# A change to a kernel

A Trainium2 kernel in raw Bass. Each change is traced through the code before it is run; then its result is given, and at the end why.

## The inputs

From the reference program:

~~~python
D_MODEL = 1024
BATCH = 1
SEQ = 256
DEPTH = 1
HEAD_DIM = 64
GRID_W = 64
NA_HEADS = 8
NA_KH = 8
NA_KW = 16
DIL_CONFIGS = ((128, 1), (512, 4), (2048, 16))
DIL_HEADS_PER_GROUP = 4
DIL_HEADS = DIL_HEADS_PER_GROUP * len(DIL_CONFIGS)
DIL_QBLOCK = 64
ROT_DIM = HEAD_DIM // 4
ROPE_THETA = 500000.0
D_FF = -(-8 * D_MODEL // (3 * 256)) * 256
EPS = 1e-6
NEG_INF = -1e30
WA = NA_HEADS * HEAD_DIM
WB = DIL_HEADS * HEAD_DIM
WB_OUT = DIL_HEADS_PER_GROUP * HEAD_DIM
W_IN = 3 * WA + 3 * WB + 2 * D_MODEL
f32 = jnp.float32
DEPTH_2 = 2
D_FF_2 = 2816
CONV_K = 4
SSM_EXPAND = 2
SSM_INNER = SSM_EXPAND * D_MODEL
SSM_HEAD_DIM = 64
SSM_HEADS = SSM_INNER // SSM_HEAD_DIM
SSM_GROUPS = 4
SSM_STATE = 128
SSM_CONV_DIM = SSM_INNER + 2 * SSM_GROUPS * SSM_STATE
SSM_CHUNK = 128
DN_HEADS = 8
DN_HEAD_K = 128
DN_HEAD_V = 128
DN_K_DIM = DN_HEADS * DN_HEAD_K
DN_V_DIM = DN_HEADS * DN_HEAD_V
DN_CONV_DIM = 2 * DN_K_DIM + DN_V_DIM
DN_CHUNK = 64
IN_DIM = sum(IN_SPLIT_SIZES)
def setup_inputs(seed=0):
    out = dict(first_inputs(seed))
    for name, value in second_inputs(seed + 1).items():
        if name != "x":
            out[name + "_2"] = value
    return out
def setup_inputs(seed=0):
    import zlib
    import numpy as np
    out = dict(_drawn_inputs(seed))
    spreads = {}
    factors = {'g_norm1': 8.0,
     'b_gate': 8.0,
     'g_qa': 8.0,
     'g_ka': 8.0,
     'g_qb': 8.0,
     'g_kb': 8.0,
     'rpb': 8.0,
     'ffn1_norm_2': 4.05,
     'ssm_conv_b_2': 3.076,
     'ssm_norm_2': 19.801,
     'dn_norm_2': 30.022,
     'ffn2_norm_2': 5.681,
     'final_norm_2': 8.712,
     'g_norm2': 3.449}
    for name, (base, spread) in spreads.items():
        noise = np.random.default_rng([zlib.crc32(name.encode()), seed]).standard_normal(out[name].shape)
        drawn = base * np.exp(spread * noise) if base else spread * noise
        out[name] = __import__('jax').numpy.asarray(drawn.astype(out[name].dtype))
    for name, factor in factors.items():
        out[name] = (out[name] * factor).astype(out[name].dtype)
    return out
~~~

## The kernel

This version passes the check below. Parts that the changes do not touch are left out, as marked.

~~~python
import concourse.bass as bass
from concourse import mybir
from contextlib import ExitStack
import numpy as np
F32 = mybir.dt.float32
F32R = mybir.dt.float32r
ACT = mybir.ActivationFunctionType
ALU = mybir.AluOpType
AX = mybir.AxisListType
P = 128
S = 256
D = 1024
KT = D // P
HD = 64
# ... lines 15 to 23 left out
NA_HEADS, DIL_SLOTS, DIL_GROUPS = 8, 4, 3
# ... lines 25 to 27 left out
XBC_TILES, QKV_TILES, ZS_TILES, ZD_TILES = 24, 24, 16, 8
CONV_TILES = XBC_TILES + QKV_TILES
# ... lines 30 to 35 left out
PANEL = 2048
RING = 3
PARTS = 2
ROUND = 6
ADA_FIRST, ADA_PANELS = 8, 24
# ... lines 41 to 43 left out
FFN_PANELS = 3 * HID_PAIRS
# ... lines 45 to 47 left out
Q_LAYERS = Q_FFN0 + FFN_PANELS
L_CONV = CONV_TILES // 2
L_ZS, L_ZD, L_GATES = ZS_TILES // 2, ZD_TILES // 2, KT
L_WIDE = L_CONV + L_ZS + L_ZD + L_GATES
L_PROJ, L_WOUT = 12, 4
LQ_FFN1 = 0
LQ_WIDE = LQ_FFN1 + FFN_PANELS
LQ_PROJ = LQ_WIDE + L_WIDE
# ... lines 56 to 64 left out
    at, out = 0, {}
# ... lines 66 to 74 left out
LEVELS = 5
UNITS_DN = 4 * LEVELS
TURNS_DN = 4 + UNITS_DN
# ... lines 78 to 83 left out
PLAIN = range(20, 26)
# ... lines 85 to 89 left out
CONSTS, CONSTS_N = columns([("ident", P), ("cum128", P), ("floor128", P), ("halves", 2), ("ident2", HD), ("pairs", HD),
                            ("levels", LEVELS * HD), ("select", 3 * P)])
ROPES, ROPES_N = columns([("swap", P), ("cos", S), ("sin", S), ("dil", DIL_GROUPS * 2 * S)])
DVE_B1, DVE_LAYER = 256, 512
def build_program(nc, w_stream, ada_stream, x_tok, final_row, pack1, pack2, consts, ropes, na_bias, out_tok):
    with ExitStack() as ctx:
        def sb(name, shape):
            return ctx.enter_context(nc.sbuf_tensor(name, shape, F32))
        def sem(name):
            return ctx.enter_context(nc.semaphore(name))
        ARENA_N = CONV_TILES * S + 10752
        ARENA = sb("ARENA", [P, ARENA_N])
# ... lines 102 to 104 left out
        ring = sb("ring", [P, RING, PANEL])
        H = sb("H", [P, 2, D])
        SQ = sb("SQ", [P, KT * S])
        U = SQ[:, :].rearrange("p (t n) -> p t n", t=KT)
        OUT = SQ[:, :].rearrange("p (t n) -> p t n", t=2)
        def sb_part(name, shape):
            return ctx.enter_context(nc.sbuf_tensor(name, shape, F32R))
        HI, LO = sb_part("HI", [P, PARTS, PANEL]), sb_part("LO", [P, PARTS, PANEL])
        UH, UL = sb_part("UH", [P, KT, S]), sb_part("UL", [P, KT, S])
# ... lines 114 to 117 left out
        CON = sb("CON", [P, CONSTS_N])
# ... lines 119 to 125 left out
        XPAD = sb("XPAD", [P, 2, 2, S + 3])
# ... lines 127 to 139 left out
        BIAS = region(2 * NA_HEADS * S).rearrange("p (m e t n) -> p m e t n", e=2, t=2, n=S)
        ROP = region(ROPES_N)
        SC_AT = taken[0]
        SC = region(2 * 1536).rearrange("p (b n) -> p b n", b=2)
# ... lines 144 to 154 left out
        ADA1 = ARENA[:, 0:ADA_FIRST * PANEL].rearrange("p (b n) -> p b n", b=ADA_FIRST)
# ... lines 156 to 160 left out
        GS = sb("GS", [P, 24])
# ... lines 162 to 205 left out
        bank_pair = [ctx.enter_context(nc.psum_tensor(f"banks{i}", [P, 1024], F32))[:, :].rearrange("p (b n) -> p b n", b=2)
                     for i in range(4)]
        bank = [bank_pair[i // 2][:, i % 2, :] for i in range(8)]
        BLOCKS = [(b, w, j) for j in range(2) for b, w in ((0, 0), (1, 0), (0, 1), (1, 1))]
        def part64(i):
            return slice(HD * i, HD * i + HD)
        def at_block(group, j):
            return slice(P * group + HD * j, P * group + HD * j + HD)
        def inverses(g):
            return TI[:, g, :].rearrange("p (b n) -> p b n", b=2)[:, :, 0:P]
        def inverse_block(b, w, j, g):
            return TI[part64(b ^ w), g, 2 * P * b + HD * j:2 * P * b + HD * j + HD]
        def matrix_block(b, w, j, g):
            return TI[part64(b ^ w), g, 2 * P * b + P + HD * j:2 * P * b + P + HD * j + HD]
        def turned_block(b, w, j, g):
            return TT[part64(b), g, at_block(b ^ w, j)]
# ... lines 222 to 230 stand in the diff
        gu_done, hid_product, hid_turned, hidh_ready = (
# ... lines 232 to 234 left out
        down_done = sem("down_done")
# ... lines 236 to 241 stand in the diff
        out_stored = sem("out_stored")
# ... lines 243 to 245 left out
        rms_ready, nrstd_ready, diag_ready, turned_done, u_ready = (
            sem("rms_ready"), sem("nrstd_ready"), sem("diag_ready"), sem("turned_done"), sem("u_ready"))
        wide_free = sem("wide_free")
# ... lines 249 to 283 left out
        first_ready, turn_done, turn_ready = sem("first_ready"), sem("turn_done"), sem("turn_ready")
        inv_u_done, inv_u_ready, inv_v_done, inv_ready = (
# ... lines 286 to 293 left out
        def con(name):
            return CON[:, CONSTS[name][0]:CONSTS[name][1]]
# ... lines 296 to 301 left out
        def tiles(x, t):
            return x.rearrange("p (t n) -> p t n", t=t)
# ... lines 304 to 309 left out
        FILL_B1_NORM1, FILL_B1_MERGE, FILL_B1_NORM2, FILL_LAYER = 0, 1, 2, 3
        FIRST_BANKS, TURN_BANKS, TURN_BANKS_WOUT = (3, 0, 1, 2), (6, 0, 1, 2), (2, 3, 0, 1)
        DOWNS_B1, DOWNS_LAYER = 2 + 3, 3 + 2 + 3
        block = ctx.enter_context(nc.Block())
        @block.sync
# ... lines 315 to 327 stand in the diff
                    load(r * RING + s, s)
            sp.dma_start(FINAL, final_row).then_inc(final_loaded, 16)
            for j in range(4):
                b, t = j // 2, j % 2
                cols = slice(b * 512, b * 512 + 512)
                sp.wait_ge(out_ready, j + 1)
                sp.dma_start(out_tok[:, t, cols], OUT[:, t, cols]).then_inc(out_stored, 16)
            sp.wait_ge(out_stored, 64)
# ... lines 336 to 349 stand in the diff
                pool.wait_ge(hi_ready, 2 * (q + 1 + panels))
                nc.gpsimd.tensor_tensor(LO[:, q % PARTS, :], ring[:, q % RING, :], HI[:, q % PARTS, :].bitcast(F32),
                                        ALU.subtract).then_inc(lo_ready, 2)
            def split_half(q, h, panels):
                pool.wait_ge(lo_ready, 2 * (q + panels) + h)
                pool.wait_ge(hi_ready, 2 * (q + panels) + h + 1)
                at = slice(h * PANEL // 2, (h + 1) * PANEL // 2)
                nc.gpsimd.tensor_tensor(LO[:, q % PARTS, at], ring[:, q % RING, at], HI[:, q % PARTS, at].bitcast(F32),
                                        ALU.subtract).then_inc(lo_ready, 1)
            split(Q_FFN0 + 1)
            for l in range(LAYERS):
                pool.wait_ge(ul_ready, KT * (FILL_LAYER + 4 * l))
# ... lines 362 to 376 left out
                for g in range(GROUPS):
                    pool.wait_ge(xdt_ready, 8 * l + g + 1)
                    nc.gpsimd.tensor_tensor(tiles(XEND[:, g * 512:(g + 1) * 512], 8),
                                            tiles(XDT[:, 0, g * 512:(g + 1) * 512], 8),
                                            spread(END_A[:, 8 * g:8 * g + 8], HD), ALU.mult).then_inc(xend_ready, 1)
                for i in range(ROW_BUFFERS, 16):
                    pool.wait_ge(seg_ready, 16 * l + i - ROW_BUFFERS + 1)
                    if i - ROW_BUFFERS >= 8:
                        pool.wait_ge(row_exp_ready, 8 * l + i - ROW_BUFFERS - 7)
# ... lines 386 to 396 stand in the diff
                at = slice(h * PANEL // 2, (h + 1) * PANEL // 2)
                return tiles(HI[:, q % PARTS, at], 2), tiles(LO[:, q % PARTS, at], 2)
# ... lines 399 to 403 left out
            def both(parts, f):
                return f(parts[0]), f(parts[1])
            def u_parts(k):
                return UH[:, k, :], UL[:, k, :]
            def turn_rows(n, p, to):
# ... lines 409 to 414 left out
                mm.then_inc(turned_done, 1)
            def scaled_turns(d, banks):
                pe.wait_ge(diag_ready, d + 1)
                for p in range(KT // 2):
                    for e in range(2):
                        for t in range(2):
                            k = 2 * p + e
                            mm = nc.tensor.matmul(bank[banks[p]][:, e * S + t * P:e * S + (t + 1) * P],
                                                  H[:, t, k * P:(k + 1) * P], DIAG[:, t, :], start=True, stop=True)
                    mm.then_inc(turned_done, 1)
            def rows_product(out, left, right, at, start, stop):
                (lh, ll), (rh, rl) = left, right
# ... lines 427 to 433 stand in the diff
                    both_k = [(k, e) for k in (2 * pair, 2 * pair + 1) for e in range(2)]
                    def part(left, k, e, right, start, stop):
# ... lines 436 to 441 stand in the diff
                        part(low, k, e, UH, start=False, stop=False)
                    pe.wait_ge(ul_ready, KT * fill + 2 * pair + 2)
                    for k, e in both_k:
                        mm = part(high, k, e, UL, start=False, stop=(k == KT - 1))
                return mm
            def wide(w, q, rounds, par, fill=None):
                if fill is not None:
                    src = both(panel(q, rounds), lambda x: tiles(x, KT))
                    pe.wait_ge(wide_free, w + 1)
                    both_tiles((bank[4 + par],), src, fill).then_inc(panel_used, 2)
# ... lines 452 to 459 stand in the diff
                    mm = product(bank[4 + par][:, e * S:(e + 1) * S], both(src, lambda x: x[:, k, e * P:(e + 1) * P]),
                                 u_parts(k), start=(k == 0), stop=(k == KT - 1))
                if e == 1:
                    mm.then_inc(panel_used, 2)
            def plain_half(w, q, rounds, par, e):
                if e == 0:
                    pe.wait_ge(panel_loaded[q % RING], 16 * (q // RING + 1) + 16 * (ROUND // RING) * rounds)
                    pe.wait_ge(wide_free, w + 1)
                src = tiles(ring[:, q % RING, :], KT)
# ... lines 469 to 471 left out
                mm.then_inc(*((panel_used, 2) if e == 0 else (lo_ready, 2)))
# ... lines 473 to 477 left out
                return nc.tensor.matmul(out, column.to_broadcast([P, P]), con("ident"), start=True, stop=True)
            def ffn(f, q0, rounds, fill, turns=None):
# ... lines 480 to 518 left out
                def down(i, q, rr, par, first=False, turning=None):
                    pe.wait_ge(hidden_ready, done + i + 1)
                    for e in range(2):
# ... lines 522 to 529 left out
                        mm.then_inc(panel_used, 1)
                        if e == 0 and turning is not None:
                            turn_hidden(*turning)
                def last_down(i, q, rr, par):
                    pe.wait_ge(hidden_ready, done + i + 1)
                    halves = [half_panel(q, e, rr) for e in range(2)]
                    for b in range(2):
                        for t in range(2):
# ... lines 538 to 541 left out
                            mm.then_inc(*((down_done, 1) if 2 * b + t < 3 else (panel_used, 2)))
# ... lines 543 to 550 left out
                gate_up(10, q0 + 29, rounds, 4)
                down(9, q0 + 31, rounds, 1, turning=(10, 0))
# ... lines 553 to 559 stand in the diff
                    src = tiles(ADA2[:, n % 2, :], KT)
                if n == ADA_FIRST:
                    pe.wait_ge(ada_taken, 1)
                for k in range(KT):
                    group = slice(k % 4 * 32, k % 4 * 32 + 32)
                    mm = nc.tensor.matmul(bank[6][group, 0:S], CPAD[:, k, 31 - n:63 - n], src[:, k, :],
# ... lines 566 to 568 left out
            def ada_columns(batch):
                pe.wait_ge(ada_taken, batch + 1)
                for e in range(2):
                    mm = nc.tensor.matmul(bank[7 - batch][:, 256 + 32 * e:288 + 32 * e], ADA_SUM[:, e * P:(e + 1) * P],
                                          FOLD, start=True, stop=True)
# ... lines 574 to 584 stand in the diff
                pe.wait_ge(hsq_ready, pr + 1)
# ... lines 586 to 591 left out
                                          SQ[:, sq:sq + S], start=(s == 0), stop=(s == (1 if first else 2)))
# ... lines 593 to 598 stand in the diff
                    pe.wait_ge(scored, NA_UNITS)
# ... lines 600 to 616 left out
            def b1_half(q, e):
# ... lines 618 to 620 left out
                src = both(panel(q), lambda x: tiles(x, KT))
# ... lines 622 to 631 left out
            def turn(u):
                if u < NA_UNITS:
                    pe.wait_ge(scaled_ready, u + 1)
                    src, at = SC[:, u % 2, :], (0, S)
                else:
                    d, g = (u - NA_UNITS) // DIL_GROUPS, (u - NA_UNITS) % DIL_GROUPS
                    pe.wait_ge(scaled_ready, NA_UNITS + d + 1)
                    src, at = SC[:, d % 2, :], (g * S, (DIL_GROUPS + g) * S)
# ... lines 640 to 682 left out
            def gate_rows(i, at):
# ... lines 684 to 686 left out
                    pe.wait_ge(gate_rows_ready, 2)
# ... lines 688 to 694 stand in the diff
                head_sums(q - 1)
                ada_rows(ADA_FIRST + q)
# ... lines 697 to 699 left out
            ada_rows(ADA_FIRST + 5)
# ... lines 701 to 758 left out
            for i in range(2):
                src = both(panel(Q_PROJ1 + i), lambda x: tiles(x, 4))
# ... lines 761 to 767 left out
            src = both(panel(Q_PROJ1 + 2), lambda x: tiles(x, 2))
# ... lines 769 to 794 left out
            with pe.Fori(0, LAYERS) as l:
                rounds = l * L_ROUNDS
                fill = FILL_LAYER + 4 * l
                w0 = WIDE0 + L_WIDE * l
# ... lines 799 to 846 left out
                    mm = nc.tensor.transpose(bank[7][:, g * P:(g + 1) * P], CONV[:, B_TILE + g, 0:P], con("ident"))
# ... lines 848 to 898 left out
                        mm = nc.tensor.matmul(bank[banks[g]][:, 0:S], con("ident")[own, 32 * g + c:32 * g + c + 1].to_broadcast([32, P]),
                                              rows[own, :], start=True, stop=True)
# ... lines 901 to 911 left out
                def qk_spread(c):
                    pe.wait_ge(qkr_ready, 2 * l + c // 2 + 1)
                    if c:
                        pe.wait_ge(qk_ready, 4 * l + c)
# ... lines 916 to 924 stand in the diff
                        group_sum((j - 3) // 2)
# ... lines 926 to 969 left out
                def first_turn(g):
# ... lines 971 to 977 left out
                    else:
                        pe.wait_ge(turn_ready, TURNS_DN * l + g - 1)
# ... lines 980 to 984 left out
                    for b, w, j in BLOCKS:
                        e = 2 * w + j
                        mm = nc.tensor.matmul(to[part64(b ^ w), b, P + HD * j:P + HD * j + HD], con("ident")[part64(b), part64(b)],
                                              MT[part64(b), g, e * P + HD * b:e * P + HD * b + HD], start=True, stop=True)
                    for w in range(2):
                        for j in range(2):
                            e = 2 * w + j
# ... lines 992 to 1031 stand in the diff
                                              con("ident")[part64(b ^ w), part64(b ^ w)], start=True, stop=True)
                    mm.then_inc(turn_done, 1)
                def last_u(g):
                    if g == 0:
                        pe.wait_ge(inv_ready, UNITS_DN * (l + 1) - 3)
                        pe.wait_ge(inv_u_ready, UNITS_DN * (l + 1))
                    elif g == 1:
                        pe.wait_ge(inv_ready, UNITS_DN * (l + 1))
# ... lines 1040 to 1047 left out
                def last_v(g):
                    pe.wait_ge(last_u_ready, 4 * l + g + 1)
                    if g < 2:
                        pe.wait_ge(turn_ready, TURNS_DN * (l + 1))
# ... lines 1052 to 1115 left out
                for g in range(4):
# ... lines 1117 to 1128 stand in the diff
                last_u(1)
# ... lines 1130 to 1166 left out
                for c in range(4):
# ... lines 1168 to 1173 left out
                    for half in range(2):
                        src = both(panel(Q_LAYERS + LQ_PROJ + 3 * c + half, rounds), lambda x: tiles(x, KT))
# ... lines 1176 to 1185 left out
                    src = both(panel(Q_LAYERS + LQ_PROJ + 3 * c + 2, rounds), lambda x: tiles(x, KT))
# ... lines 1187 to 1195 left out
        def _(act):
# ... lines 1197 to 1200 left out
            def split_half(q, h, rounds=0):
                act.wait_ge(panel_loaded[q % RING], 16 * (q // RING + 1) + 16 * (ROUND // RING) * rounds)
                if q >= PARTS:
                    act.wait_ge(panel_used, 2 * (q - PARTS + ROUND * rounds) + h + 1)
                at = slice(h * PANEL // 2, (h + 1) * PANEL // 2)
                nc.scalar.activation(HI[:, q % PARTS, at], ring[:, q % RING, at], ACT.Copy).then_inc(hi_ready, 1)
            def split(q, rounds=0):
                split_half(q, 0, rounds)
                split_half(q, 1, rounds)
            def fill_high(counter, before):
                for k in range(KT // 2):
                    act.wait_ge(counter, before(k))
                    nc.scalar.activation(UH[:, 2 * k:2 * k + 2, :], U[:, 2 * k:2 * k + 2, :],
                                         ACT.Copy).then_inc(uh_ready, 2)
# ... lines 1215 to 1295 left out
            load_root()
# ... lines 1297 to 1305 stand in the diff
                                     scale=1.0 / HD).then_inc(hrms_ready, 1)
            def panel_out(q):
                split(q + PARTS)
                kind, i = B1_ORDER[q]
                act.wait_ge(panel_used, 2 * (q + 1))
                if kind == "value":
                    nc.scalar.activation(VT[:, :, i * S:(i + 1) * S], tiles(bank[4 + q % 2][:, :], 2),
                                         ACT.Copy).then_inc(wide_free, 1)
# ... lines 1314 to 1317 left out
                nc.scalar.activation(PROJ[:, at:at + 2, :], tiles(bank[4 + q % 2][:, :], 2), ACT.Copy).then_inc(wide_free, 1)
                if kind == "head":
                    act.wait_ge(wide_free, q + 3)
# ... lines 1321 to 1404 left out
            with act.Fori(0, LAYERS) as l:
                used0 = Q_LAYERS + L_PANELS * l
                rounds = L_ROUNDS * l
                fill = FILL_LAYER + 4 * l
                def ahead(q):
                    split(Q_LAYERS + q + PARTS, rounds)
# ... lines 1411 to 1493 left out
                                         CONV[:, 4 * g:4 * g + 4, :], ACT.Square).then_inc(ysq_ready, 1)
# ... lines 1495 to 1504 stand in the diff
                        act.wait_ge(yg_ready, 8 * l + j - 1)
                    nc.scalar.activation(tiles(ZT[:, j % 2, :], 2), tiles(bank[4 + j % 2][:, :], 2),
                                         ACT.Silu).then_inc(wide_free, 1)
                    if j < SCAN_CONV // 2:
                        for i in range(2):
                            conv_silu(L_CONV - SCAN_CONV + 2 * j + i)
# ... lines 1511 to 1522 left out
                def late_gate(j):
                    q = LQ_WIDE + L_CONV + L_ZS + j
                    ahead(q)
                    act.wait_ge(panel_used, 2 * (used0 + q + 1))
# ... lines 1527 to 1542 left out
                def first_turned(g):
                    act.wait_ge(turn_done, TURNS_DN * l + g + 1)
                    pair = bank_pair[1 if g % 2 == 0 else 3]
# ... lines 1546 to 1655 left out
        def _(dve):
# ... lines 1657 to 1677 left out
            def split_half(q, h, rounds=0):
                dve.wait_ge(hi_ready, 2 * (q + ROUND * rounds) + h + 1)
                at = slice(h * PANEL // 2, (h + 1) * PANEL // 2)
                nc.vector.tensor_tensor(LO[:, q % PARTS, at], ring[:, q % RING, at], HI[:, q % PARTS, at].bitcast(F32),
                                        ALU.subtract).then_inc(lo_ready, 1)
            def split(q, rounds=0):
                dve.wait_ge(hi_ready, 2 * (q + 1 + ROUND * rounds))
                nc.vector.tensor_tensor(LO[:, q % PARTS, :], ring[:, q % RING, :], HI[:, q % PARTS, :].bitcast(F32),
                                        ALU.subtract).then_inc(lo_ready, 2)
# ... lines 1687 to 1700 left out
                    ins = nc.vector.tensor_scalar(DIAG[:, t, :], con("ident"), NRSTD[:, t:t + 1], None, ALU.mult)
# ... lines 1702 to 1718 left out
            def scaled_fill(n, fill, gain, shift=None, banks=TURN_BANKS):
                for p in range(KT // 2):
                    dve.wait_ge(turned_done, 4 * n + p + 1)
                    for e in range(2):
                        k = 2 * p + e
                        nc.vector.tensor_scalar(U[:, k, :], bank[banks[p]][:, e * S:(e + 1) * S], gain[:, k:k + 1],
                                                None if shift is None else shift[:, k:k + 1], ALU.mult,
                                                *(() if shift is None else (ALU.add,))).then_inc(u_ready, 1)
                    if p:
                        fill_low(fill, p - 1)
                fill_low(fill, KT // 2 - 1)
# ... lines 1730 to 1777 left out
            def residual(j, src, scale):
                b, t = j // 2, j % 2
                cols = slice(b * 512, b * 512 + 512)
                if isinstance(scale, float):
                    nc.vector.scalar_tensor_tensor(H[:, t, cols], src, scale, H[:, t, cols],
                                                   ALU.mult, ALU.add).then_inc(residual_ready, 1)
                    return
                need(step(nc.vector.tensor_tensor(RTMP[:, j % 2, :], src, scale[:, cols], ALU.mult)))
                nc.vector.tensor_tensor(H[:, t, cols], H[:, t, cols], RTMP[:, j % 2, :], ALU.add).then_inc(residual_ready, 1)
# ... lines 1787 to 1789 left out
            def ada_take(batch):
                dve.wait_ge(ada_rows_done, (ADA_FIRST, ADA_PANELS)[batch])
                nc.vector.tensor_copy(ADA_SUM[:, :], bank[6][:, 0:S]).then_inc(ada_taken, 1)
            def ada_copy(batch):
                dve.wait_ge(ada_done, batch + 1)
                n = (slice(0, ADA_FIRST), slice(ADA_FIRST, ADA_PANELS))[batch]
                nc.vector.tensor_tensor(mods[:, :, n], tiles(bank[7 - batch][:, 256:320], 2)[:, :, n], b_ada[:, :, n],
                                        ALU.add).then_inc(ada_copied, 1)
# ... lines 1798 to 1818 stand in the diff
                nc.vector.reciprocal(HROOT[:, :], HROOT[:, :]).then_inc(hrstd_ready, 1)
            gains = [GS[:, 16:17]] * 2 + [pk1("g_ka")] * 2 + [GS[:, 17:18]] * 3 + [pk1("g_kb")] * 3
            def head_norm(pr):
                dve.wait_ge(hspread_done, pr // 2 + 1)
                x = PROJ[:, 2 * pr:2 * pr + 2, :]
                nc.vector.scalar_tensor_tensor(x, x, gains[pr], bank_pair[pr % 2][:, :, 0:S],
                                               ALU.mult, ALU.mult).then_inc(hnorm_ready, 1)
            def rotate(pr):
# ... lines 1827 to 1831 left out
                nc.vector.tensor_tensor(x, x, tiles(SQ[:, pr % 4 * 512:pr % 4 * 512 + 512], 2), ALU.add).then_inc(heads_ready, 1)
# ... lines 1833 to 1840 left out
            def na_score(n):
# ... lines 1842 to 1846 left out
                for e in range(2):
                    add = nc.vector.tensor_tensor(SC[:, n % 2, e * S:(e + 1) * S], bank[e][:, 0:S],
# ... lines 1849 to 1852 left out
            def dil_score(d, g):
# ... lines 1854 to 1857 left out
                for e in range(2):
                    at = (e * DIL_GROUPS + g) * S
                    add = nc.vector.tensor_tensor(SC[:, d % 2, at:at + S], bank[e][:, 0:S],
# ... lines 1861 to 1969 left out
            with dve.Fori(0, LAYERS) as l:
# ... lines 1971 to 1974 left out
                fill = FILL_LAYER + 4 * l
                def ahead(q):
                    split(Q_LAYERS + q + PARTS, rounds)
# ... lines 1978 to 2016 left out
                def convolve(j, b):
                    steps = 16 + 192 * l + 8 * j
                    dve.wait_ge(wide_free, WIDE0 + L_WIDE * l + j + 3)
                    for tap in (3, 2, 1, 0):
                        for e2 in range(2):
                            acc, src = conv_out[:, j, e2 * S:(e2 + 1) * S], XPAD[:, b, e2, tap:tap + S]
# ... lines 2023 to 2029 left out
                def convolve_tile(j, b, e2):
# ... lines 2031 to 2033 left out
                    for n, tap in enumerate((2, 1, 0)):
                        src, wt = XPAD[:, b, e2, tap:tap + S], w3[:, j, 4 * e2 + tap:4 * e2 + tap + 1]
# ... lines 2036 to 2072 left out
                def scan_out(m):
# ... lines 2074 to 2076 left out
                    for e2 in range(4):
                        x_ = CONV[:, 4 * g + e2, tok]
                        ins = nc.vector.scalar_tensor_tensor(x_, x_, pk2("ssm_d", 4 * g + e2),
                                                             bank[2 + m % 2][:, e2 * P:(e2 + 1) * P], ALU.mult, ALU.add)
                    ins.then_inc(y_taken, 1)
                for i in range(16):
                    mix(i)
                    if i % 2 == 0 and i >= 2:
                        scan_out(i // 2 - 1)
# ... lines 2086 to 2095 stand in the diff
                    rms = GRMS[:, GROUP_SLOT[g], :]
                    need(step(nc.vector.reciprocal(rms, rms)))
# ... lines 2098 to 2110 left out
                def qk_norm(c):
                    dve.wait_ge(qkb_done, 4 * l + c + 1)
                    for g in range(4):
# ... lines 2114 to 2124 stand in the diff
                    nc.vector.tensor_tensor(x_, x_, tiles(ZT[:, j % 2, :], 2), ALU.mult).then_inc(yg_ready, 1)
# ... lines 2126 to 2168 left out
                def inverse_masked(n):
                    dve.wait_ge(inv_u_done, UNITS_DN * l + n + 1)
                    if n >= 2:
                        dve.wait_ge(inv_v_done, UNITS_DN * l + n - 1)
                    v = n // 4
                    mask = con("levels")[:, v * HD:(v + 1) * HD]
                    nc.vector.tensor_tensor(UB[:, n % 2, 0:2 * P].rearrange("p (r j n) -> p r j n", r=2, j=2),
                                            bank_pair[0][:, :, 0:P].rearrange("p r (j n) -> p r j n", j=2),
                                            mask.unsqueeze(1).unsqueeze(1).to_broadcast([P, 2, 2, HD]),
                                            ALU.mult).then_inc(inv_u_ready, 1)
                def inverse_update(n):
                    g = n % 4
                    dve.wait_ge(inv_v_done, UNITS_DN * l + n + 1)
                    if n >= 4:
# ... lines 2183 to 2189 stand in the diff
                                            spread(BETA[:, g // 2, 4 * (g % 2):4 * (g % 2) + 4], P), ALU.mult).then_inc(vn_ready, 1)
                def right_side(b):
                    dve.wait_ge(ks_done, 2 * l + b + 1)
                    for e in range(4):
                        at = slice(e * P, (e + 1) * P)
# ... lines 2195 to 2349 left out
    for at in (0, HD):
# ... lines 2351 to 2374 left out
    at = np.where(seen, row_off * (2 * NA_KW - 1) + col_off, flat.shape[1] - 1)
# ... lines 2376 to 2430 left out
~~~

## The check

Each version is built for the chip and then run in the instruction-level simulator with its race detector on. The run must end, and the outputs must be finite and agree with the reference within bounds. A version can fail by a data race, a semaphore race, a deadlock, NaN or inf, wrong values, a read of memory that it has not written, or a refusal by the build. The simulator fills memory that was never written with NaN and refuses most reads of bytes that still belong to an earlier tile.

## Change 1, to the kernel above

~~~diff
--- before.py
+++ after.py
@@ -222,9 +222,8 @@
         panel_loaded = [sem(f"panel_loaded{i}") for i in range(RING)]
         hi_ready, lo_ready = sem("hi_ready"), sem("lo_ready")
         panel_used = sem("panel_used")
-        early_low = sem("early_low")
         uh_ready, ul_ready = sem("uh_ready"), sem("ul_ready")
-        ada1_loaded = [sem(f"ada1_loaded{i}") for i in range(ADA_FIRST // 2)]
+        ada1_loaded = [sem(f"ada1_loaded{i}") for i in range(ADA_FIRST // 2 + 1)]
         ada2_loaded = [sem(f"ada2_loaded{i}") for i in range(2)]
         ada_rows_done, ada_taken, ada_done, ada_copied = (
             sem("ada_rows_done"), sem("ada_taken"), sem("ada_done"), sem("ada_copied"))
@@ -236,6 +235,7 @@
         oth_ready, otl_ready = sem("oth_ready"), sem("otl_ready")
         branch_hi, branch_lo = sem("branch_hi"), sem("branch_lo")
         x_loaded, pack1_loaded, consts_loaded = sem("x_loaded"), sem("pack1_loaded"), sem("consts_loaded")
+        ident_loaded = sem("ident_loaded")
         bias_loaded = sem("bias_loaded")
         ropes_loaded, pack2_loaded = sem("ropes_loaded"), sem("pack2_loaded")
         fills_done = sem("fills_done")
@@ -315,13 +315,15 @@
         def _(sp):
             sp.dma_start(PK1[:, :], pack1).then_inc(pack1_loaded, 16)
             sp.dma_start(H[:, :, :], x_tok).then_inc(x_loaded, 16)
-            sp.dma_start(CON[:, :], consts).then_inc(consts_loaded, 16)
+            sp.dma_start(con("ident"), consts[:, 0:P]).then_inc(ident_loaded, 16)
             for i in range(ADA_FIRST):
-                sp.dma_start(ADA1[:, i, :], ada_stream[i]).then_inc(ada1_loaded[i // 2], 16)
+                sp.dma_start(ADA1[:, i, :], ada_stream[i]).then_inc(ada1_loaded[min(i // 2, i - 3)], 16)
             def load(q, slot):
                 sp.dma_start(ring[:, slot, :], w_stream[q]).then_inc(panel_loaded[slot], 16)
             for q in range(RING):
                 load(q, q)
+                if q == 1:
+                    sp.dma_start(CON[:, P:CONSTS_N], consts[:, P:CONSTS_N]).then_inc(consts_loaded, 16)
             with sp.Fori(1, N_PANELS // RING) as r:
                 for s in range(RING):
                     sp.wait_ge(lo_ready, 2 * ((r - 1) * RING + s + 1))
@@ -336,14 +338,21 @@
         @block.gpsimd
         def _(pool):
             pool.wait_ge(ada_rows_done, ADA_FIRST)
+            pool.wait_ge(hi_ready, 1)
             for b in range(2):
                 pool.dma_start(ADA2[:, b, :], ada_stream[ADA_FIRST + b]).then_inc(ada2_loaded[b], 16)
-            for b in range(2):
-                pool.dma_start(BIAS[:, 2 * b:2 * b + 2, :, :, :], na_bias[b]).then_inc(bias_loaded, 16)
-            pool.dma_start(ROP, ropes).then_inc(ropes_loaded, 16)
+            for k in range(KT // 2):
+                pool.wait_ge(uh_ready, 2 * k + 2)
+                at = slice(2 * k, 2 * k + 2)
+                nc.gpsimd.tensor_tensor(UL[:, at, :], U[:, at, :], UH[:, at, :].bitcast(F32), ALU.subtract).then_inc(ul_ready, 2)
             for n in range(ADA_FIRST + 2, ADA_PANELS):
                 pool.wait_ge(ada_rows_done, n - 1)
                 pool.dma_start(ADA2[:, n % 2, :], ada_stream[n]).then_inc(ada2_loaded[n % 2], 16)
+                if n in (ADA_FIRST + 2, ADA_FIRST + 3):
+                    b = n - ADA_FIRST - 2
+                    pool.dma_start(BIAS[:, 2 * b:2 * b + 2, :, :, :], na_bias[b]).then_inc(bias_loaded, 16)
+                if n == ADA_FIRST + 5:
+                    pool.dma_start(ROP, ropes).then_inc(ropes_loaded, 16)
             pool.wait_ge(consts_loaded, 16)
             def split(q, panels=0):
                 pool.wait_ge(lo_ready, 2 * (q + panels))
@@ -386,11 +395,8 @@
                     load_rows(i)
         @block.tensor
         def _(pe):
-            def panel(q, rounds=0, early=None):
-                if early is None:
-                    pe.wait_ge(lo_ready, 2 * (q + 1 + ROUND * rounds))
-                else:
-                    pe.wait_ge(early_low, early)
+            def panel(q, rounds=0):
+                pe.wait_ge(lo_ready, 2 * (q + 1 + ROUND * rounds))
                 return HI[:, q % PARTS, :], LO[:, q % PARTS, :]
             def half_panel(q, h, rounds=0):
                 pe.wait_ge(lo_ready, 2 * (q + ROUND * rounds) + h + 1)
@@ -427,7 +433,7 @@
                 nc.tensor.matmul(out, lh[:, at], rh, start=start, stop=False)
                 nc.tensor.matmul(out, lh[:, at], rl, start=False, stop=False)
                 return nc.tensor.matmul(out, ll[:, at], rh, start=False, stop=stop)
-            def both_tiles(outs, src, fill):
+            def both_tiles(outs, src, fill, halves=None):
                 one_bank = len(outs) == 1
                 high, low = src
                 for pair in range(KT // 2):
@@ -436,6 +442,8 @@
                         out = outs[0][:, e * S:(e + 1) * S] if one_bank else outs[e]
                         return nc.tensor.matmul(out, left[:, k, e * P:(e + 1) * P], right[:, k, :], start=start, stop=stop,
                                                 skip_group_check=True)
+                    if halves is not None and pair == 2:
+                        pe.wait_ge(lo_ready, halves + 2)
                     pe.wait_ge(uh_ready, KT * fill + 2 * pair + 2)
                     for k, e in both_k:
                         part(high, k, e, UH, start=(k == 0 and not (one_bank and e)), stop=False)
@@ -452,8 +460,8 @@
                     return
                 for e in range(2):
                     wide_half(w, q, rounds, par, e)
-            def wide_half(w, q, rounds, par, e, early=None):
-                src = both(panel(q, rounds, early), lambda x: tiles(x, KT))
+            def wide_half(w, q, rounds, par, e):
+                src = both(panel(q, rounds), lambda x: tiles(x, KT))
                 if e == 0:
                     pe.wait_ge(wide_free, w + 1)
                 for k in range(KT):
@@ -553,7 +561,7 @@
                 last_down(10, q0 + 32, rounds, 0)
             def ada_rows(n):
                 if n < ADA_FIRST:
-                    pe.wait_ge(ada1_loaded[n // 2], 32)
+                    pe.wait_ge(ada1_loaded[min(n // 2, n - 3)], 32 if n < ADA_FIRST - 2 else 16)
                     src = tiles(ADA1[:, n, :], KT)
                 else:
                     pe.wait_ge(ada2_loaded[n % 2], 16 * ((n - ADA_FIRST) // 2 + 1))
@@ -574,11 +582,13 @@
                 mm.then_inc(ada_done, 1)
             pe.wait_ge(fills_done, 1)
             pe.wait_ge(c_ready, 1)
-            pe.wait_ge(consts_loaded, 16)
+            pe.wait_ge(ident_loaded, 16)
             scaled_turns(0, FIRST_BANKS)
             for n in range(ADA_FIRST):
                 ada_rows(n)
             ada_columns(0)
+            for _ in range(5):
+                nc.tensor.matmul(bank[5][:, 0:S], con("ident"), H[:, 0, 0:S], start=True, stop=True)
             def head_sums(pr):
                 if pr == 0:
                     pe.wait_ge(halves_ready, 1)
@@ -593,6 +603,7 @@
                 mm.then_inc(hss_ready, 1)
             def head_spread(c):
                 if c == 0:
+                    pe.wait_ge(consts_loaded, 16)
                     pe.wait_ge(hrstd_ready, 1)
                 elif c == 2:
                     pe.wait_ge(hrstd_ready, 2)
@@ -688,7 +699,9 @@
                 for j in range(KT):
                     mm = spread_tokens(bank[6 + j // 4][:, j % 4 * P:(j % 4 + 1) * P], MOD[:, at + j:at + j + 1])
                 mm.then_inc(gate_rows_done, 1)
-            wide(0, 0, 0, 0, FILL_B1_NORM1)
+            pe.wait_ge(lo_ready, 1)
+            pe.wait_ge(wide_free, 1)
+            both_tiles((bank[4],), (tiles(HI[:, 0, :], KT), tiles(LO[:, 0, :], KT)), FILL_B1_NORM1, 0).then_inc(panel_used, 2)
             ada_rows(ADA_FIRST)
             for q in range(1, 5):
                 b1_panel(q)
@@ -916,9 +929,7 @@
                     spread_rows(c, QROOT[:, c // 2, :], Q_BANKS).then_inc(qkb_done, 1)
                 for j in range(L_ZS):
                     if L_CONV + j not in PLAIN:
-                        for e in range(2):
-                            wide_half(w0 + L_CONV + j, Q_LAYERS + LQ_WIDE + L_CONV + j, rounds, j % 2, e,
-                                      l + 1 if L_CONV + j == PLAIN[-1] + 1 else None)
+                        wide(w0 + L_CONV + j, Q_LAYERS + LQ_WIDE + L_CONV + j, rounds, j % 2)
                     if 4 <= j:
                         qk_spread(j - 4)
                     if j % 2 == 1 and j >= 3:
@@ -992,40 +1003,42 @@
                             mm = nc.tensor.matmul(to[part64(w), 0, 2 * P + HD * j:2 * P + HD * j + HD], con("ident")[part64(0), part64(0)],
                                                   MT[part64(0), g, e * P + HD:e * P + P], start=True, stop=True)
                     mm.then_inc(turn_done, 1)
-                def inverse_u(n):
+                def inverse_u(n, r=0):
                     g = n % 4
                     if n < 4:
                         pe.wait_ge(turn_ready, TURNS_DN * l + g + 1)
                     else:
-                        pe.wait_ge(inv_ready, UNITS_DN * l + n - 3)
+                        pe.wait_ge(inv_ready, UNITS_DN * l + 4 * r + n - 3)
                     if n == 0:
                         pe.wait_ge(v_taken, 4 * l + 3)
                         pe.wait_ge(k_taken, 2 * l + 1)
                     else:
-                        pe.wait_ge(inv_u_ready, UNITS_DN * l + n)
+                        pe.wait_ge(inv_u_ready, UNITS_DN * l + 4 * r + n)
                     pe.nop(nofuse=True)
                     for b, w, j in BLOCKS:
                         mm = nc.tensor.matmul(bank_pair[0][part64(b), b ^ w, HD * j:HD * j + HD], matrix_block(b, w, j, g),
                                               inverse_block(b, w, j, g), start=True, stop=True)
                     mm.then_inc(inv_u_done, 1)
-                def inverse_v(n):
+                def inverse_v(n, r=0):
                     g = n % 4
-                    pe.wait_ge(inv_u_ready, UNITS_DN * l + n + 1)
-                    if n >= 4:
-                        pe.wait_ge(turn_ready, TURNS_DN * l + n + 1)
+                    pe.wait_ge(inv_u_ready, UNITS_DN * l + 4 * r + n + 1)
+                    if n >= 2:
+                        pe.wait_ge(turn_ready, TURNS_DN * l + 4 * r + n + 1)
                     if n == 0:
+                        pe.wait_ge(wide_free, 2 + w0 + L_CONV + L_ZS + 4)
+                    elif n == 1:
                         pe.wait_ge(turn_ready, TURNS_DN * l + 3)
                     else:
-                        pe.wait_ge(inv_ready, UNITS_DN * l + n)
+                        pe.wait_ge(inv_ready, UNITS_DN * l + 4 * r + n - 1)
                     pe.nop(nofuse=True)
                     for b, w, j in BLOCKS:
-                        mm = nc.tensor.matmul(bank_pair[1][part64(b ^ w), b, HD * j:HD * j + HD], turned_block(b, w, j, g),
+                        mm = nc.tensor.matmul(bank_pair[2 - n % 2][part64(b ^ w), b, HD * j:HD * j + HD], turned_block(b, w, j, g),
                                               UB[part64(b), n % 2, at_block(b ^ w, j)], start=True, stop=True)
                     mm.then_inc(inv_v_done, 1)
-                def inverse_turn(n):
+                def inverse_turn(n, r=0):
                     g = n % 4
-                    pe.wait_ge(inv_ready, UNITS_DN * l + n + 1)
-                    pe.wait_ge(turn_ready, TURNS_DN * l + n + 4)
+                    pe.wait_ge(inv_ready, UNITS_DN * l + 4 * r + n + 1)
+                    pe.wait_ge(turn_ready, TURNS_DN * l + 4 * r + n + 4)
                     pe.nop(nofuse=True)
                     for b, w, j in BLOCKS:
                         mm = nc.tensor.matmul(bank_pair[3][part64(b), b ^ w, HD * j:HD * j + HD], inverse_block(b, w, j, g),
@@ -1117,12 +1130,20 @@
                     first_turn(g)
                 inverse_u(0)
                 inverse_u(1)
-                for n in range(UNITS_DN):
+                inverse_v(0)
+                inverse_u(2)
+                inverse_v(1)
+                inverse_u(3)
+                inverse_turn(0)
+                with pe.Fori(0, LEVELS - 1) as r:
+                    for n in range(2, 6):
+                        inverse_v(n, r)
+                        inverse_u(n + 2, r)
+                        inverse_turn(n - 1, r)
+                for n in range(UNITS_DN - 2, UNITS_DN):
                     inverse_v(n)
-                    if n + 2 < UNITS_DN:
-                        inverse_u(n + 2)
-                    if n:
-                        inverse_turn(n - 1)
+                    inverse_turn(n - 1)
+                pe.wait_ge(inv_ready, UNITS_DN * (l + 1) - 1)
                 late_wide(L_ZD, 0)
                 inverse_turn(UNITS_DN - 1)
                 last_u(0)
@@ -1297,9 +1318,17 @@
             for j in range(4):
                 square(0, j)
             root(0)
-            split(0)
-            split(1)
-            fill_high(u_ready, lambda k: 2 * k + 2)
+            def first_high(k):
+                act.wait_ge(u_ready, 2 * k + 2)
+                nc.scalar.activation(UH[:, 2 * k:2 * k + 2, :], U[:, 2 * k:2 * k + 2, :], ACT.Copy).then_inc(uh_ready, 2)
+            split_half(0, 0)
+            first_high(0)
+            split_half(0, 1)
+            first_high(1)
+            first_high(2)
+            split_half(1, 0)
+            first_high(3)
+            split_half(1, 1)
             def head_root(i):
                 act.wait_ge(hss_ready, (NA_PAIRS, HEAD_PAIRS)[i])
                 nc.scalar.activation(HROOT[:, :], bank[7 * i][:, 0:S], ACT.Sqrt, bias=EPST[:, :],
@@ -1495,10 +1524,9 @@
                 def qk_root(i):
                     act.wait_ge(qkss_done, 2 * l + i + 1)
                     nc.scalar.activation(QROOT[:, i, :], bank[6 + i][:, 0:S], ACT.Sqrt, bias=EPST[:, :]).then_inc(qkrms_ready, 1)
-                ahead(LQ_WIDE + L_CONV)
                 act.wait_ge(y_taken, 8 * l + 8)
                 for j in range(L_ZS):
-                    if 1 <= j < L_ZS - 1:
+                    if j < L_ZS - 1:
                         ahead(LQ_WIDE + L_CONV + j)
                     act.wait_ge(lo_ready if L_CONV + j in PLAIN else panel_used, 2 * (used0 + LQ_WIDE + L_CONV + j + 1))
                     if j >= 2:
@@ -1798,21 +1826,29 @@
                 dve.wait_ge(ada_copied, batch + 1)
             sum_squares(0)
             reciprocal_rms(0)
-            dve.wait_ge(consts_loaded, 16)
+            dve.wait_ge(ident_loaded, 16)
             diagonals(0)
             ident4 = tiles(con("ident"), 4)
             need(step(nc.vector.tensor_tensor(FOLD, ident4[:, 0, :], ident4[:, 1, :], ALU.add)))
             need(step(nc.vector.tensor_tensor(FOLD, FOLD, ident4[:, 2, :], ALU.add)))
             need(step(nc.vector.tensor_tensor(FOLD, FOLD, ident4[:, 3, :], ALU.add)))
             ada_take(0)
-            split(0)
             shift1, scale1, gate1, shift2, scale2, gate2 = [MOD[:, 8 * i:8 * i + 8] for i in range(6)]
             ada_copy(0)
             step(nc.vector.scalar_tensor_tensor(GS[:, 0:8], scale1, 1.0, pk1("g1", 0, 8), ALU.add, ALU.mult))
             step(nc.vector.tensor_scalar(GS[:, 16:17], pk1("g_qa"), HD ** -0.5, None, ALU.mult))
             need(step(nc.vector.tensor_scalar(GS[:, 17:18], pk1("g_qb"), HD ** -0.5, None, ALU.mult)))
-            scaled_fill(0, FILL_B1_NORM1, GS[:, 0:8], shift1, FIRST_BANKS)
-            split(1)
+            for p in range(KT // 2):
+                dve.wait_ge(turned_done, p + 1)
+                for k in (2 * p, 2 * p + 1):
+                    at = k % 2 * S
+                    nc.vector.tensor_scalar(U[:, k, :], bank[FIRST_BANKS[p]][:, at:at + S], GS[:, k:k + 1], shift1[:, k:k + 1],
+                                            ALU.mult, ALU.add).then_inc(u_ready, 1)
+                if p in (0, 2):
+                    split_half(0, p // 2)
+            split_half(1, 0)
+            split_half(1, 1)
+            dve.wait_ge(consts_loaded, 16)
             nc.vector.tensor_copy(HALVES[:, 30:32], con("halves")).then_inc(halves_ready, 1)
             def head_reciprocal(i):
                 dve.wait_ge(hrms_ready, i + 1)
@@ -2086,10 +2122,6 @@
                     for p, at in enumerate((-2,) + SCAN_SLOTS):
                         if 4 <= i - at <= 5:
                             convolve_tile(L_CONV - SCAN_CONV + p, p % 2, i - at - 4)
-                q26 = Q_LAYERS + LQ_WIDE + PLAIN[-1] + 1
-                dve.wait_ge(hi_ready, 2 * (q26 + 1 + ROUND * rounds))
-                nc.vector.tensor_tensor(LO[:, q26 % PARTS, :], ring[:, q26 % RING, :], HI[:, q26 % PARTS, :].bitcast(F32),
-                                        ALU.subtract).then_inc(early_low, 1)
                 scan_out(7)
                 def group_norm(g):
                     dve.wait_ge(yrms_ready, 4 * l + g + 1)
@@ -2114,11 +2146,9 @@
                         x_ = QKV[:, 4 * c + g, :]
                         ins = nc.vector.tensor_tensor(x_, x_, bank[Q_BANKS[g]][:, 0:S], ALU.mult)
                     ins.then_inc(qk_ready, 1)
-                dve.wait_ge(early_low, l + 1)
-                dve.wait_ge(lo_ready, 2 * (q26 + ROUND * rounds))
-                dve.sem_inc(lo_ready, 2)
+                dve.wait_ge(lo_ready, 2 * (Q_LAYERS + LQ_WIDE + PLAIN[-1] + 1 + ROUND * rounds))
                 for j in range(L_ZS):
-                    if 1 <= j < L_ZS - 1:
+                    if j < L_ZS - 1:
                         ahead(LQ_WIDE + L_CONV + j)
                     dve.wait_ge(wide_free, 2 + WIDE0 + L_WIDE * l + L_CONV + j + 1)
                     x_ = CONV[:, 2 * j:2 * j + 2, :]
@@ -2183,7 +2213,7 @@
                         dve.wait_ge(inv_ready, UNITS_DN * l + n - 3)
                     if n >= UNITS_DN - 4:
                         nc.vector.memset(tiles(TT[part64(1), g, :], 4)[:, :, part64(0)], 0.0)
-                    nc.vector.tensor_tensor(inverses(g), inverses(g), bank_pair[1][:, :, 0:P], ALU.subtract).then_inc(inv_ready, 1)
+                    nc.vector.tensor_tensor(inverses(g), inverses(g), bank_pair[2 - n % 2][:, :, 0:P], ALU.subtract).then_inc(inv_ready, 1)
                 def new_values(g):
                     dve.wait_ge(vn_done, 4 * l + g + 1)
                     nc.vector.tensor_tensor(tiles(VN[:, g, :], 4), tiles(bank[g][:, :], 4),
~~~

### Trace

1. The hunks in order.
   - Semaphores: `early_low` goes, `ada1_loaded` becomes five semaphores, and `ident_loaded` is new.
   - Sync queue: the identity is loaded alone, and the `ADA1` loads increment `ada1_loaded[min(i // 2, i - 3)]`. The rest of `CON` loads after ring panel 1.
   - Pool: a wait on `hi_ready` is added, the four `UL` subtractions move here, and the `BIAS` and `ROP` loads are deferred.
   - PE: `panel` and `wide_half` lose `early`, and `both_tiles` gains `halves`. `ada_rows` uses the new index and count. `scaled_turns` waits on `ident_loaded`, and five filler matmuls go into bank 5. `head_spread` waits on `consts_loaded`. The first wide product is opened up, and the z panels use `wide`.
   - PE inverse: `inverse_u/v/turn` take `r`, V products alternate `bank_pair[2 - n % 2]`, and a `Fori` replaces most of the unrolled loop.
   - ACT: the first splits are interleaved with `first_high`, and the z `ahead` calls become regular.
   - DVE: half splits are interleaved with the first fill, the early LO is removed, and the update reads the alternating pair.

2. The `ada1_loaded` increments. `ADA_FIRST` is 8 and the list is built with `range(ADA_FIRST // 2 + 1)`, giving indices 0 to 4. The index `min(i // 2, i - 3)` by hand:
   - i=0: min(0, -3) = -3
   - i=1: min(0, -2) = -2
   - i=2: min(1, -1) = -1
   - i=3: min(1, 0) = 0
   - i=4: min(2, 1) = 1
   - i=5: min(2, 2) = 2
   - i=6: min(3, 3) = 3
   - i=7: min(3, 4) = 3
   A negative index into a Python list is legal, so -3, -2 and -1 name semaphores 2, 3 and 4.

3. Totals per semaphore follow. Semaphore 0 gets 16 (i=3), semaphore 1 gets 16 (i=4), and semaphore 2 gets 32 (i=0, 5). Semaphore 3 gets 48 (i=1, 6, 7), and semaphore 4 gets 16 (i=2). Each load is issued once, outside any loop.

4. The waits are `pe.wait_ge(ada1_loaded[min(n // 2, n - 3)], 32 if n < ADA_FIRST - 2 else 16)`.
   - n=0: semaphore 2 at 32. It has 32 once loads 0 and 5 land, so it passes.
   - n=1: semaphore 3 at 32. Two of the three loads 1, 6, 7 suffice.
   - n=2: semaphore 4 at 32. Its only increment is 16.
   Could another line raise semaphore 4? The printed code increments these semaphores only in the `for i in range(ADA_FIRST)` loop, so the value stays at 16. The wait at n=2 can never be met. The same holds for n=3 (semaphore 0) and n=4 (semaphore 1).

5. Does PE reach n=2? Its waits before it are `fills_done`, `c_ready`, `ident_loaded` at 16 and `diag_ready` at 1. `ident_loaded` gets 16 from the identity load. DVE waits on the same value before `diagonals(0)`, whose inputs come from `H`. ACT runs `square` and `root(0)` before any changed line. Nothing changed keeps PE from `ada_rows(0)`, and it then stops inside `ada_rows(2)`.

6. What stops behind it: Pool begins with `pool.wait_ge(ada_rows_done, ADA_FIRST)` and DVE's `ada_take(0)` waits for the same 8. `turned_done` is already given, but DVE cannot pass `ada_take(0)` to write `U`, so `first_high(0)` on ACT waits on `u_ready`. Sync waits on `lo_ready` at 2 in its `Fori`, and `lo_ready` has no writer left running. Every engine is blocked for ever.

7. The n=1 wait deserves its own question. It asks for 32 of 48 from three DMAs that all may be in flight. The Trainium skill's page on DMA says DMAs are not ordered with one another on the engines, and that in-flight DMAs sharing one semaphore can meet a wait before a particular one has landed. So loads 6 and 7 could satisfy it while `ADA1[:, 1, :]` is incomplete. That is a genuine semaphore ambiguity, dependent on timing or on the detector's strictness. The n=2 hang depends on neither.

8. The remaining start-up. `CON` is divided at column P, and `con("ident")` is the first entry. DVE waits `consts_loaded` before `halves`, PE before `head_spread(0)`, and Pool before its later work. The pieces do not overlap. Pool's `UL` products read SBUF only, wait `uh_ready` at 2, 4, 6, 8 and add 2 each, totalling `KT` = 8 on `ul_ready`. That agrees with the `ul_ready` thresholds in `both_tiles`.

9. The half splits: ACT issues half (0,0), then `first_high(0)`. DVE writes `U` for p=0 before waiting on `hi_ready` at 1, and for p=2 before waiting at 2, whereas ACT needs only u_ready 2 before half (0,1). No cycle appears. In `both_tiles`, `halves` is 0, so k=4..7 wait `lo_ready` at 2. Those k lie in the second half of the panel.

10. The inverse loop: r runs 0..3 and n runs 2..5, giving V units 2..17, U units 4..19 and turns 1..16. The tail gives V 18, turn 17, V 19, turn 18, then turn 19 after `late_wide`. All 20 units occur once. V unit N waits for `inv_ready` N-1, meaning unit N-2, the previous owner of its pair, has been consumed. Parity and `g` survive a shift by 4. Unit 0 uses banks 4 and 5 after `wide_free`, and `late_wide(L_ZD, 0)` waits `inv_ready` at 19, which covers unit 18's read of those banks. The loop closes.

11. Removing `early_low` also removes `dve.sem_inc(lo_ready, 2)`. The regular `ahead` at j=0 on both ACT and DVE now supplies that panel's hi and lo increments, so the count per layer is kept. DVE retains the wait for PE's earlier `lo_ready` increments before it.

12. Ranking: the hang at `ada_rows(2)` needs 32 on a semaphore that receives 16, on every schedule. The ambiguous wait at n=1 comes one step earlier in program order but is only a possible report. The forecast is that the run stops in a deadlock at the third ada panel, with a semaphore race as the alternative reading.

Verdict before the run: it deadlocks (chance of passing: 2 in 100).

### Result

The version failed with a semaphore race.

~~~text
SemaphoreRace: PE (I-323) waits for semaphore $111 ada1_loaded3 >= 32, which can be met by SP (I-69) (incremented it to 32) and also by SP (I-70) (incremented it to 48): on hardware the wait may pass after either.
~~~

## Trying a fix

Step 7 found this race: I-69 and I-70 are loads 6 and 7, raising `ada1_loaded3` to 32 and 48 around the n=1 wait for 32. Steps 2 to 4 give the slip, `min` for `max`. `max` in the load and the wait pairs panels 0 to 5 and gives 6 and 7 their own semaphores.

~~~diff
--- before.py
+++ after.py
@@ -318,5 +318,5 @@
             sp.dma_start(con("ident"), consts[:, 0:P]).then_inc(ident_loaded, 16)
             for i in range(ADA_FIRST):
-                sp.dma_start(ADA1[:, i, :], ada_stream[i]).then_inc(ada1_loaded[min(i // 2, i - 3)], 16)
+                sp.dma_start(ADA1[:, i, :], ada_stream[i]).then_inc(ada1_loaded[max(i // 2, i - 3)], 16)
             def load(q, slot):
                 sp.dma_start(ring[:, slot, :], w_stream[q]).then_inc(panel_loaded[slot], 16)
@@ -562,5 +562,5 @@
             def ada_rows(n):
                 if n < ADA_FIRST:
-                    pe.wait_ge(ada1_loaded[min(n // 2, n - 3)], 32 if n < ADA_FIRST - 2 else 16)
+                    pe.wait_ge(ada1_loaded[max(n // 2, n - 3)], 32 if n < ADA_FIRST - 2 else 16)
                     src = tiles(ADA1[:, n, :], KT)
                 else:
~~~

The indices become 0, 0, 1, 1, 2, 2, 3, 4, so the totals are 32, 32, 32, 16 and 16, exactly the counts waited for. No wait can pass on part of its loads, and none starves at n=2. The patch adds no increment. The remaining risk is a fault hidden behind start-up, in the Pool `UL` work or the inverse loop, whose printed counts agree. Chance of passing: 87 in 100.

The patched version passed the check.

The run confirms that `max` in the load and in the wait removes the race, and the check found no second fault behind it; the patched version was not run on a chip. The patch cures the fault: each wait now asks for the whole total of its semaphore. It gives up no overlap and no part of the change, and the code shows no other place to mend.

## Why change 1 failed

The rule that decides the case is the message's: a wait must not be one that different increments can meet. An increment that the wait did not count is safe when it is ordered after the wait, or after the increments that the wait counted. Nothing orders the third load so here. Before the change the index was `i // 2` over four semaphores: two loads each, and a wait for 32, the whole total.

A chip would be harmed too (not run). The Trainium skill's page on DMA says a semaphore shared by DMAs in flight can reach a threshold before a given one has landed, so PE could read `ADA1[:, 1, :]` early. By the code's arithmetic, the n = 2 wait for 32 on semaphore 4, which gets only 16, then never ends.

The trace in hindsight. Step 12 went wrong. It ranked "the hang at `ada_rows(2)`" first and called the n = 1 wait "only a possible report". Steps 4 and 7 had already found that wait, with the right semaphore and the right three loads. The false assumption is in step 7, which called the fault "dependent on timing or on the detector's strictness". But PE issues `ada_rows(n)` in order of n, so PE comes to the wait at n = 1 before the one at n = 2, and the check runs with a race detector. Three unordered increments of 16 against a threshold of 32 can be judged from the counts alone, whichever load lands first.

Step 5 made the same slip: it took PE from n = 0 to `ada_rows(2)` without stopping at n = 1.

The hang of step 4 is in the failing version by arithmetic, though no run reached it. The patched version does not have it, since `max` sends loads 2 and 3 to semaphore 1, which totals 32.

To carry over. When DMA loads are regrouped over a list of semaphores by a computed index, tabulate the index for every load, negatives included, and compare each semaphore's total with each wait. A total above the threshold from DMAs in flight together is a semaphore race, unless the surplus increments are ordered after the wait or after those that it counted, and it outranks a hang that stands later on the waiting engine.
